# A change to a kernel

A Trainium2 kernel in Tile. Each change is traced through the code before it is run; then its result is given, and at the end why.

## The inputs

From the reference program:

~~~python
D_MODEL = 1024
BATCH = 1
SEQ = 128
DEPTH = 2
DEC_BATCH = 1
DEC_SEQ = 512
PAST_LEN = 128
GRID_W = 64
N_EVEN = (DEPTH + 1) // 2
N_ODD = DEPTH // 2
NA_HEADS = 8
NA_HEAD_DIM = 64
NA_WIDTH = NA_HEADS * NA_HEAD_DIM
NA_ROWS_MAX = 8
NA_COLS = 16
RPB_ROWS = 2 * NA_ROWS_MAX - 1
RPB_COLS = 2 * NA_COLS - 1
LRU_WIDTH = 512
LRU_BLOCKS = 8
LRU_BLOCK = LRU_WIDTH // LRU_BLOCKS
LRU_C = 8.0
CONV_WIDTH = 4
CONV_PAD_L = 2
CONV_PAD_R = 1
DIFF_HEADS = 8
DIFF_HEAD_DIM = 64
DIFF_WIDTH = DIFF_HEADS * 2 * DIFF_HEAD_DIM
EVEN_IN = 4 * NA_WIDTH + 2 * LRU_WIDTH
EVEN_OUT = NA_WIDTH + LRU_WIDTH
ODD_IN = 4 * DIFF_WIDTH
ROPE_BASE = 10000.0
Q_BLOCK = 128
EPS = 1e-6
NEG_INF = -1e30
kernel_name = 'hybrid_natten_rglru_diffattn_prefix_step'
~~~

The reference program's inputs, by name, type and shape:

~~~text
x_prompt: float32 [1, 128, 1024]
x_sample: float32 [1, 512, 1024]
c: float32 [1, 1024]
cache_na_k: float32 [1, 1, 128, 8, 64]
cache_na_v: float32 [1, 1, 128, 8, 64]
state_lru: float32 [1, 1, 2, 512]
cache_diff_k: float32 [1, 1, 128, 8, 128]
cache_diff_v: float32 [1, 1, 128, 8, 128]
c_ctx: float32 [1024]
e_norm: float32 [1, 1024]
e_ada_w: float32 [1, 1024, 3072]
e_ada_b: float32 [1, 3072]
e_w_in: float32 [1, 1024, 3072]
e_rpb: float32 [1, 8, 15, 31]
e_conv_w: float32 [1, 4, 512]
e_conv_b: float32 [1, 512]
e_lru_wa: float32 [1, 2, 8, 64, 64]
e_lru_ba: float32 [1, 2, 512]
e_lru_wx: float32 [1, 2, 8, 64, 64]
e_lru_bx: float32 [1, 2, 512]
e_lru_lam: float32 [1, 2, 512]
e_w_out: float32 [1, 1024, 1024]
o_norm: float32 [1, 1024]
o_ada_w: float32 [1, 1024, 3072]
o_ada_b: float32 [1, 3072]
o_w_in: float32 [1, 1024, 4096]
o_lq1: float32 [1, 64]
o_lk1: float32 [1, 64]
o_lq2: float32 [1, 64]
o_lk2: float32 [1, 64]
o_sub_g: float32 [1, 128]
o_w_out: float32 [1, 1024, 1024]
final_norm: float32 [1024]
~~~

## The kernel

This version passes the check below. Parts that the changes do not touch are left out, as marked.

~~~python
import heapq
import math
from contextlib import ExitStack
import numpy as np
import concourse.bass as bass
import concourse.tile as tile
from concourse import mybir
F32 = mybir.dt.float32
F32R = mybir.dt.float32r
BF16 = mybir.dt.bfloat16
AF = mybir.ActivationFunctionType
ALU = mybir.AluOpType
AX = mybir.AxisListType
PSUM = bass.MemoryType.PSUM
DRAM = bass.MemoryType.DRAM
D = 1024
KT = 8
LAT = 512
CTX = 128
TOK = LAT + CTX
HALF = TOK // 2
NB = LAT - HALF
XL = LAT + CTX + 4
CO = LAT + 4
EPS = 1e-6
NEG = -1e30
LAM_INIT = 0.8 - 0.6 * math.exp(-0.3)
# ... lines 28 to 35 stand in the diff
E1_LAG = (0.61, 2.33)
# ... lines 37 to 49 stand in the diff
OD_PV = (19.6, 22.14, 24.1)
OD_END = (24.9, 5.33, 25.66)
OD_LAG = (4.35, 5.89, 6.5, 0.45)
OD_CTX = (3.82, 1.94, 1.4)
OD_LAST = (19.0, 25.0, 27.76, 25.29, 24.9)
# ... lines 55 to 60 stand in the diff
    V, S, G, PE, SP = nc.vector, nc.scalar, nc.gpsimd, nc.tensor, nc.sync
    A, B = slice(0, 64), slice(64, 128)
    ROWS = (A, B)
    def sbuf(stack, name, **kw):
        return stack.enter_context(tc.tile_pool(name=name, bufs=1, reuse_waits="tile", **kw))
    class Psum:
        def __init__(self, stack, name, **bufs):
            self.pools = {
                tag: stack.enter_context(tc.tile_pool(name=f"{name}_{tag}", bufs=n, space=PSUM, reuse_waits="tile"))
                for tag, n in bufs.items()
            }
        def __call__(self, tag, name, shape=(128, 512)):
            return self.pools[tag].tile(list(shape), F32, tag=tag, name=name)
    const = ctx.enter_context(tc.tile_pool(name="const", bufs=1))
    main = ctx.enter_context(tc.tile_pool(name="main", bufs=1))
    wp = ctx.enter_context(tc.tile_pool(name="wp", bufs=3))
    dram = ctx.enter_context(tc.tile_pool(name="dram", bufs=1, space=DRAM))
    spill = dram.tile([5, 128, D], F32, tag="spill", name="spill")
    spill2 = dram.tile([5, 128, D], F32, tag="spill2", name="spill2")
    def cload(name, shape, eng=G):
        t = const.tile(list(shape), F32, tag=name, name=name)
        eng.dma_start(t, I[name])
        return t
    def split(hi, lo, src, lag=0.0, eng=V, done=None):
        S.copy(hi, src)
        after(lag, lambda: (eng.tensor_tensor(lo, src, hi.bitcast(F32), ALU.subtract), done and done()))
# ... lines 87 to 100 stand in the diff
                self.loaded += 1
        def split(self, n, lag=0.0):
            while self.done <= min(n, len(self.todo) - 1) and self.done != self.hold:
                self.load(self.done)
                src, shape, name, pool, bufs = self.todo[self.done]
                pool = self.pools.get(pool, pool) if isinstance(pool, str) else pool
                if callable(pool):
                    hi, lo = pool()
# ... lines 109 to 114 stand in the diff
                    split(hi[:, c], lo[:, c], st[:, c], lag, eng, lambda n=self.done: put("w", n))
                self.ready[self.done] = (hi, lo)
                self.done += 1
                self.load(self.done + 1)
        def get(self, n):
            self.split(n)
            need(("w", n))
            return self.ready[n]
        def ahead(self, n):
            z = self.phase
            self.split(n + 1, globals()["LAG_" + z][0])
            after(globals()["LAG_" + z][1], lambda: self.split(n + 2, globals()["LAG_" + z][0]))
    W = Weights()
    clock = {"now": None, "side": [], "n": 0}
    def at(pos, fn):
        clock["n"] += 1
        heapq.heappush(clock["side"], (pos, clock["n"], fn))
    def after(lag, fn):
        if clock["now"] is None or not lag:
            fn()
        else:
            at(clock["now"] + lag, fn)
    def run(fill, side=()):
        clock["now"] = 0.0
        for pos, fn in side:
            at(pos, fn)
        q = clock["side"]
# ... lines 142 to 146 left out
        while q:
            clock["now"], _, fn = heapq.heappop(q)
# ... lines 149 to 155 left out
    def put(*key):
        emitted[key] = emitted.get(key, 0) + 1
    def need(*keys, n=1):
        for key in keys:
            assert emitted.get(key, 0) >= n, key
# ... lines 161 to 167 left out
    SP.dma_start(cvec, I["cvec"])
# ... lines 169 to 178 left out
    S.activation(th, cvec, AF.Tanh, scale=0.5)
    sc = const.tile([128, KT, 32], F32, tag="csilu", name="csilu")
    V.scalar_tensor_tensor(sc, th, 1.0, cvec, ALU.add, ALU.mult)
# ... lines 182 to 186 left out
    u0, u1, u2, u3, ch, cn = (const.tile([128, 8], F32, tag=f"u{n}", name=f"u{n}") for n in range(6))
    def lru_consts():
        ops = [
# ... lines 190 to 192 left out
            lambda: V.tensor_scalar(u3, lam, -1.0, 0.0, ALU.mult, ALU.max),
# ... lines 194 to 197 left out
            lambda: V.memset(u2, 1.0 / 19.0),
        ]
        for n in range(8, -1, -1):
            ops += [lambda: V.tensor_tensor(u2, u2, u1, ALU.mult), lambda n=n: V.tensor_scalar_add(u2, u2, 1.0 / (2 * n + 1))]
        return ops + [
# ... lines 203 to 209 stand in the diff
    oT = main.tile([128, KT, TOK], F32, tag="oT", name="oT")
    def rms(xt, pool, name):
        junk = pool.tile([128, D], BF16, tag="junk", name="junk" + name)
        ssq = pool.tile([128, 1], F32, tag="ssq", name="ssq" + name, bufs=4)
        S.activation(junk, xt, AF.Square, accum_out=ssq)
        v = pool.tile([128, 1], F32, tag="var", name="var" + name, bufs=4)
        V.tensor_scalar(v, ssq, 1.0 / D, EPS, ALU.mult, ALU.add)
        r = pool.tile([128, 1], F32, tag="rstd", name="rstd" + name, bufs=4)
        G.tensor_tensor(r, v, mhalf, ALU.pow)
        return r
    xsrc = [I["xs"][128 * t : 128 * t + 128, :] for t in range(4)] + [I["xp"]]
    Vhl = [vp.tile([128, 8, 128], F32R, tag=f"Vhl{t}", name=f"Vhl{t}") for t in range(5)]
    Vc = vp.tile([128, 512], F32, tag="Vc", name="Vc")
    wv_id = [W.add(I["e_wv"][q], [128, 2, 512], f"wv{q}") for q in range(4)]
    xn = []
    def ada_load(L, j, pool, bufs):
        sts = []
        for q in range(2):
            st = pool.tile([128, 4, 256], F32, tag="ast", name=f"ast{L}{j}{q}", bufs=bufs)
            SP.dma_start(st, I[f"{L}_ada_w"][j, q])
            sts.append(st)
        return sts
    def ada_mod(L, j, sts):
# ... lines 233 to 238 left out
        S.copy(msb, pa[:, 0:256])
        return msb
    def ada_fin(L, j, msb, pre=None):
# ... lines 242 to 249 left out
        V.tensor_scalar(M[:, j, 0:2], p2[:, 0:2], adab[L][:, 2 * j : 2 * j + 1], None, ALU.add)
        V.tensor_scalar(M[:, j, 2:4], p2[:, 2:4], adab[L][:, 2 * j + 1 : 2 * j + 2], normg[L][:, j : j + 1], ALU.add, ALU.mult)
        return p2
    ast = {0: ada_load("e", 0, zp, 6)}
    for t in range(5):
        xt = zp.tile([128, D], F32, tag=f"x{t}", name=f"x{t}")
        SP.dma_start(xt, xsrc[t])
# ... lines 257 to 271 left out
        for _ in range(n):
# ... lines 273 to 297 left out
    def e0_v(j, tiles):
        wh, wl = W.get(wv_id[j // 2])
# ... lines 300 to 314 left out
    for j in range(KT):
        if j % 2 == 0:
            W.load(j // 2 + 1)
# ... lines 318 to 323 left out
        if j % 2 == 1 and j + 1 < KT:
            W.split(j // 2 + 1)
# ... lines 326 to 333 left out
    def wcol(wname, idx, name):
        return W.add(I[wname][idx], [128, KT, 128], name)
# ... lines 336 to 339 left out
            wid[f"q{i + 1}"] = wcol("e_w", i + 1, f"q{i + 1}")
            wid[f"k{i + 1}"] = wcol("e_w", 5 + i, f"k{i + 1}")
    for i in range(2):
        wid[f"gb{i}"] = wcol("e_w", 16 + i, f"gb{i}")
    order_e2 = [(w[:2], int(w[2])) for w in LRU_ORD.split()]
# ... lines 345 to 354 stand in the diff
        src = vps[t].rearrange("p (h d) -> p h d", d=64)
        S.copy(Vhl[t][:, :, 0:64], src)
        V.tensor_tensor(Vhl[t][:, :, 64:128], src, Vhl[t][:, :, 0:64].bitcast(F32), ALU.subtract)
    S.copy(Vc, vps[4])
    SP.dma_start(O["na_v"], Vc)
    e0.close()
    e1 = ExitStack()
    ep = sbuf(e1, "e1")
    ps = Psum(e1, "e1", pj=3, s=2, t=2, o=1)
    def proj(n, name, evac):
        cur = {}
        def task(hb, kt):
            if kt == 0:
                cur["ps"] = ps("pj", f"{name}_{hb}")
            wh, wl = W.get(n)
            c = slice(HALF * hb, HALF * hb + HALF)
            mm3(cur["ps"][:, 0:HALF], wh[:, kt], wl[:, kt], hT_hi[:, kt, c], hT_lo[:, kt, c], kt == 0, kt == KT - 1)
            if hb == 0 and kt == 1:
                W.ahead(n)
# ... lines 374 to 376 left out
    def proj_raw(pool, n, name, scale, tag, done):
        st = {}
        def evac(hb, pp):
# ... lines 380 to 382 left out
            else:
# ... lines 384 to 386 left out
                done(st["raw"], st["cx"])
        return proj(n, name, evac)
    def proj_silu(pool, n, name, done, out=None, tag="sgt"):
        st = {"sg": out}
        def evac(hb, pp):
            if hb == 0 and out is None:
# ... lines 393 to 395 left out
            V.scalar_tensor_tensor(st["sg"][:, HALF * hb : HALF * hb + HALF], t, 1.0, pp[:, 0:HALF], ALU.add, ALU.mult)
            if hb == 1:
                done(st["sg"])
# ... lines 399 to 412 left out
        tiles = [pool.tile([128, 2, n], F32R, tag=f"{name}{b}", name=f"{name}{b}") for b in range(2)]
# ... lines 414 to 436 left out
        st = pool.tile(list(shape), F32, tag=tag, name=name + "_st")
# ... lines 438 to 450 left out
    def window(k, t):
        w0, step = KEYS[t]
# ... lines 453 to 462 left out
    def biases(h):
# ... lines 464 to 470 left out
        ):
            src = rb[:, :, jj + 8 : jj + 8 + n].rearrange("p r j -> p j r")
            dst = Tm[:, kind, 8 * d0 : 8 * (d0 + n)].rearrange("p (j r) -> p j r", r=8)
# ... lines 474 to 482 left out
    def na_head(i, a, pos):
        h = 2 * i + a
        rows = ROWS[a]
        st = {"P": [], "rs": [], "T": {}}
# ... lines 487 to 524 left out
        def pv(gi):
# ... lines 526 to 534 left out
            for g in order:
                ph, pl = st["T"].pop(g)
                if g == 1:
                    parts = ((4, ob[:], slice(0, 512)),)
                elif g == 0:
                    parts = ((0, ob[:, 0:256], slice(0, 256)), (1, ob[:, 128:384], slice(256, 512)))
                else:
                    parts = ((2, ob[:, 256:512], slice(0, 256)),
# ... lines 543 to 560 left out
    def na_ctx(i, pos):
        st = {}
        def c1():
            st["p"], st["rs"], rest = ctx_scores(ep, pair[i]["qc"], pair[i]["kc"], f"e{i}", [ps("s", f"cs{i}{a}")[:, 0:128] for a in range(2)])
            rest()
        def c2():
            store_k(ep, pair[i]["kc"], f"e{i}", O["na_k"][:, 128 * i : 128 * i + 128], ps("t", f"ktpe{i}")[:, 0:128])()
# ... lines 568 to 570 left out
        def c3():
# ... lines 572 to 574 left out
            st["pT"] = ep.tile([128, 256], F32, tag="cpT", name=f"cpT{i}")
            S.copy(st["pT"], tp[:, 0:256])
        def c4():
# ... lines 578 to 582 left out
            V.scalar_tensor_tensor(oT[:, i, LAT:TOK], po[:, 0:128], 0.5, pair[i]["sg"][:, LAT:TOK], ALU.mult, ALU.mult)
        return [(pos + p, f) for p, f in zip(NC_POS, (c1, c2, c3, c4))]
    def q_done(i):
        def f(r, cx):
            pair.setdefault(i, {})["Q"] = Q2 = ep.tile([128, 2, LAT], F32R, tag="Q", name=f"Q{i}", bufs=2)
            after(E1_LAG[0], lambda: (stack_q(Q2, r), put("q", i)))
            pair[i]["qc"] = cx
        return f
    def k_done(i):
        def f(r, cx):
            pair[i]["KH"] = KH = ep.tile([128, 2, LAT], F32R, tag="KH", name=f"KH{i}", bufs=2)
            pair[i]["KL"] = KL = KLs[i % 2]
            after(E1_LAG[1], lambda: (stack_k(KH, KL, r), put("k", i)))
            pair[i]["kc"] = cx
        return f
    def q_fill(i):
        return proj_raw(ep, wid[f"q{i}"], f"q{i}", 0.125, "rq", q_done(i))
    def k_fill(i):
        return proj_raw(ep, wid[f"k{i}"], f"k{i}", 1.0, "rk", k_done(i))
    ada_st = {}
    def ada_fill(j):
        def a():
            ada_st["m"] = ada_mod("o", j, ada_st.pop(j))
            if j + 1 < KT:
                ada_st[j + 1] = ada_load("o", j + 1, ep, 2)
# ... lines 608 to 617 stand in the diff
        g, f = f[16:], f[:16]
        for n in range(2):
            a0, a1 = ada_fill(2 * i + n)
            ja, jb = 4, 10
            jb = max(ja, jb)
            f += g[16 * n : 16 * n + ja] + a0 + g[16 * n + ja : 16 * n + jb] + a1 + g[16 * n + jb : 16 * n + 16]
        start = now + E1_POS[i][0]
# ... lines 625 to 630 stand in the diff
        fill += f
    run(fill, side)
    e1.close()
    ev.close()
    eg = ExitStack()
# ... lines 636 to 638 left out
    lp = sbuf(e2, "e2")
# ... lines 640 to 642 left out
    for n in range(2):
        XB = lp.tile([128, XL + 4], F32, tag=f"XB{n}", name=f"XB{n}")
        G.memset(XB, 0.0)
        XBs.append(XB)
    HX = XL // 2
# ... lines 648 to 659 stand in the diff
            n, c0 = (HALF, 0) if hb == 0 else (NB, HALF // 8)
            dst = XB[:, 2 : 2 + LAT].rearrange("p (r c) -> p c r", c=64)[:, c0 : c0 + n // 8, :]
            S.copy(dst, pp[:, 0:n].rearrange("p (c r) -> p c r", r=8))
            if hb:
                S.copy(XB[:, CO + 2 : CO + 2 + CTX], pp[:, NB:HALF])
                xc = lp.tile([128, XL], F32, tag="xc", name=f"xc{i}", bufs=3)
                S.activation(xc, XB[:, 0:XL], AF.Identity, bias=convw[:, i, 4:5], scale=convw[:, i, 0:1])
                for k in range(1, 4):
                    V.scalar_tensor_tensor(xc, XB[:, k : k + XL], convw[:, i, k : k + 1], xc, ALU.mult, ALU.add)
                xh = lp.tile([128, XL], F32R, tag="xh", name=f"xh{i}", bufs=2)
                xl = lp.tile([128, XL], F32R, tag="xl", name=f"xl{i}", bufs=2)
                after(XB_LAG, lambda: (split(xh[:], xl[:], xc[:]), put("xs", i)))
                lru_st[i] = {"xc": xc, "xh": xh, "xl": xl}
        return proj(wid[f"xb{i}"], f"xb{i}", evac)
    def lru_gate(i, g):
# ... lines 675 to 682 stand in the diff
        for hb in range(2):
            c = slice(HX * hb, HX * hb + HX)
            mm3(pp[:, hb, 0:HX], gh[:, g], gl[:, g], st["xh"][:, c], st["xl"][:, c], True, True)
# ... lines 686 to 712 stand in the diff
        aa, hs, u = st["aa"], st["thr"], st["thi"]
        L, C = slice(0, LAT), slice(CO, CO + CTX)
        V.tensor_tensor_scan(hs[:, 0, L], aa[:, 0, L], u[:, 0, L], st0[:, i : i + 1], ALU.mult, ALU.add)
        V.tensor_tensor_scan(hs[:, 0, C], aa[:, 0, C], u[:, 0, C], 0.0, ALU.mult, ALU.add)
        def rev(x, s):
# ... lines 718 to 729 stand in the diff
        V.scalar_tensor_tensor(o, hs[:, 0, CO : CO + CTX], 0.5, o, ALU.mult, ALU.mult)
    held = {}
    def out_fill(wids, kts, items, prep, tmp, xout, name, hooks, hold=None):
        st = {}
        last = len(kts) - 1
        def mm(k, n):
            t, half = items[k]
            if n == 0:
# ... lines 738 to 740 left out
                if hold is None or t >= HOLD:
                    st["ps"] = ps("pj", f"op{name}{half}{t}")
                else:
# ... lines 744 to 746 left out
                    elif t >= 2 and hold == 0:
                        held.setdefault(t, []).append(ps("pj", f"op{half}{t}"))
                    st["ps"] = held[t][half]
            first, final = hold != 1 or t >= HOLD, hold != 0 or t >= HOLD
            hi, lo, x, G_ = st[k]
            wh, wl = W.get(wids[half][n // 2])
            mm3(st["ps"], hi(kts[n]), lo(kts[n]), wh[:, n % 2], wl[:, n % 2], n == 0 and first, n == last and final)
            if n == 1 and k + 2 < len(items):
                st[k + 2] = prep(*items[k + 2])
            if (k, n) in hooks:
                hooks[k, n]()
            if n == last and final:
                tm = tmp(k)
                V.tensor_tensor(tm, st["ps"], gate[:, t // 4, 512 * half : 512 * half + 512], ALU.mult)
                G_.tensor_tensor(x, x, tm, ALU.add)
                xout(t, half, x)
        return [(0.65, lambda k=k, n=n: mm(k, n)) for k in range(len(items)) for n in range(last + 1)]
    def gate_fill(L, out, pool, tag, bufs, gbufs=1):
        st = {}
        def load(half):
            if half == 0:
                st["bb"] = pool.tile([128, D], F32, tag="gbias", name=f"gbias{L}")
                SP.dma_start(st["bb"], I[f"{L}_ada_bg"].partition_broadcast(128))
            st[half] = []
            for q in range(4):
                t = pool.tile([128, 2, 512], F32, tag=tag, name=f"astg{L}{half}{q}", bufs=bufs)
                SP.dma_start(t, I[f"{L}_ada_g"][half, q])
                st[half].append(t)
# ... lines 775 to 796 left out
        return lambda: load(0), [[(1.84, lambda: mm(0))], [(0.86, lambda: bc(0))], [(1.84, lambda: mm(1))], [(0.86, lambda: bc(1))]]
    selb, selb_cp = load_r(lp, "lws", "selb", [128, 2, 128])
    selb_cp()
    le0, ge = gate_fill("e", lambda: gate, lp, "ast", 5)
    le0()
    xa = []
    def prep_a(t, half):
        if not xa:
            xa.append([x2[:, n] for x2 in (lp.tile([128, 2, 512], F32, tag=tag, name="xae" + tag) for tag in ("xa", "gbias")) for n in range(2)])
            xa.extend([None] * 5)
        c = slice(128 * t, 128 * t + 128)
        if half == 0:
            xa[1 + t] = lp.tile([128, 2, 4, 128], F32R, tag="ast", name=f"ooa{t}", bufs=5)
            split(xa[1 + t][:, 0], xa[1 + t][:, 1], oT[:, 0:4, c])
# ... lines 811 to 814 left out
        SP.dma_start(x, xsrc[t][:, 512 * half : 512 * half + 512])
        return (lambda kt: oo[:, 0, kt]), (lambda kt: oo[:, 1, kt]), x, (V if (1, 0, 1, 0, 0, 1, 1, 0, 0, 0)[2 * t + half] else G)
    def tmp_a(k):
        return lp.tile([128, 512], F32, tag=("gsh", "gsl")[k % 2], name=f"optmpae{k}")
    def xout_ea(t, half, x):
        after(E2_LAG[1], lambda: SP.dma_start(spill2[t, :, 512 * half : 512 * half + 512], x))
    hooks = {}
    for h in range(2):
        hooks[5 * h, 2] = lambda h=h: W.split(woa[h][0] + 2, E2_LAG[0])
        hooks[5 * h + 4, 2] = lambda h=h: W.split(woa[h][1] + 2, E2_LAG[0])
    fa = out_fill(woa, (0, 1, 2, 3), [(t, h) for h in range(2) for t in (*range(HOLD, 5), *range(HOLD))], prep_a, tmp_a, xout_ea, "ea", hooks, 0)
    W.phase = "E2"
# ... lines 827 to 830 left out
    xb_end[0] = sum(c for c, _ in fill) + 0.1
    parts = ge[:]
    for kind, i in order_e2[1:]:
        if kind == "oa":
            fill += fa[20 * i : 20 * i + 20]
            continue
        f = xb_fill(i) if kind == "xb" else gb_fill(i)
        for n in (0, 1):
            if parts:
                z = (7, 14)[n]
                f = f[:z] + parts.pop(0) + f[z:]
        fill += f
# ... lines 843 to 850 stand in the diff
            side += [(g + b, lambda i=i: lru_b(i))]
    run(fill, side)
    SP.dma_start(O["lru"], fin)
    e2.close()
    def cache_v(pr):
        W.add(I["df_cv"][:, 256 * pr : 256 * pr + 256], [128, 256], f"cv{pr}", lambda: (vt[pr]["h"][4], vt[pr]["l"][4]))
# ... lines 857 to 862 left out
    vt = {}
    vq = ExitStack()
    vp0 = sbuf(vq, "vq")
    v_alloc(vp0, 0)
    e3 = ExitStack()
# ... lines 868 to 873 stand in the diff
    cache_v(0)
    e3st = {}
    def prep_b(t, half):
        c = slice(512 * half, 512 * half + 512)
        if half == 0:
# ... lines 879 to 881 left out
            SP.dma_start(xt, spill2[t] if t >= HOLD else xsrc[t])
            split(oh[:], ol[:], oT[:, 4:8, 128 * t : 128 * t + 128])
            e3st[t] = (xt, oh, ol)
        xt, oh, ol = e3st[t]
        return (lambda kt: oh[:, kt - 4]), (lambda kt: ol[:, kt - 4]), xt[:, c], G
    def tmp_b(k):
        return op.tile([128, 512], F32, tag="optmp", name=f"optmpe{k}", bufs=2)
    def xout_eb(t, half, x):
        if half:
            after(E3_LAG[0], lambda: e3_norm(t))
    def e3_norm(t):
        xt = e3st[t][0]
        SP.dma_start(spill[t], xt)
# ... lines 895 to 899 left out
        after(E3_LAG[1], scale)
    def e3_h(t):
# ... lines 902 to 906 left out
        for kt in range(KT):
            src = tp[:, kt // 4, 128 * (kt % 4) : 128 * (kt % 4) + 128]
            if kt < 4 or kt == 7:
                S.activation(hf[:, kt], src, AF.Identity, bias=M[:, kt, v : v + 1], scale=M[:, kt, 2 + v : 3 + v])
            else:
                V.tensor_scalar(hf[:, kt], src, M[:, kt, 2 + v : 3 + v], M[:, kt, v : v + 1], ALU.mult, ALU.add)
        sl = slice(128 * t, 128 * t + 128)
        split(hT_hi[:, :, sl], hT_lo[:, :, sl], hf[:], E3_LAG[2], done=lambda: put("h", t))
    def v_mm(pr, t, q):
        if q == 0:
            vt["ps"] = ps("pj", f"ov{pr}{t}")
        if t == 1 and q == 1:
            W.ahead(wvo[pr][1 if pr else 0])
        pp = vt["ps"][:, 0:256]
        sl = slice(128 * t, 128 * t + 128)
        need(("h", t))
        wh, wl = W.get(wvo[pr][q // 2])
        for kt in (2 * q, 2 * q + 1):
            mm3(pp, hT_hi[:, kt, sl], hT_lo[:, kt, sl], wh[:, kt % 4], wl[:, kt % 4], kt == 0, kt == KT - 1)
        if q == 3:
            d = vt[pr]
            if t < 4:
                split(d["h"][t][:], d["l"][t][:], pp)
            else:
                S.copy(d["c"], pp)
                SP.dma_start(O["df_v"][:, 256 * pr : 256 * pr + 256], d["c"])
    def v_fill(pr):
        return [(0.66, lambda t=t, q=q: v_mm(pr, t, q)) for t in ((4, 0, 1, 2, 3) if pr else range(5)) for q in range(4)]
    gate_o = []
    def new_gate():
        if not gate_o:
# ... lines 938 to 944 stand in the diff
    side = [(E3_POS[t], lambda t=t: e3_h(t)) for t in range(5)]
    vf = v_fill(0)
    fill += vf
    for z, part in ((48, go[3]), (41, go[2]), (43, go[1]), (28, go[0]), (11, [(0.0, le0)])):
        fill[z:z] = part
    W.phase = "E3"
    run(fill, side)
# ... lines 952 to 958 left out
    SP.dma_start(ropes, I["rope"])
    subg = dp.tile([128, 1], F32, tag="subg", name="subg")
    G.dma_start(subg, I["sub_g"])
    lq = dp.tile([128, 4, 64], F32, tag="cp", name="lq")
    G.dma_start(lq, I["lq"])
# ... lines 964 to 967 left out
    def diff_consts():
        V.tensor_scalar(onesr, ident, 0.0, 1.0, ALU.mult, ALU.add)
        V.tensor_scalar_mul(subg, subg, 0.5 * (1.0 - LAM_INIT))
        V.tensor_tensor(ld, lq[:, 0:4:2], lq[:, 1:4:2], ALU.mult)
        V.tensor_reduce(le, ld, AX.X, ALU.add)
        S.activation(le, le, AF.Exp)
        V.tensor_tensor(nlam, le[:, 1:2], le[:, 0:1], ALU.subtract)
# ... lines 975 to 979 left out
    def rope(raw, name):
# ... lines 981 to 983 left out
        G.tensor_tensor(raw, raw, ropes[:, 0], ALU.mult)
        V.stream_shuffle(t3, t2, swap)
        G.tensor_tensor(raw, raw, t3, ALU.add)
# ... lines 987 to 1112 left out
    def split67(h, t):
        if not o67:
            o67.extend([vp0.tile([128, 2, 128], F32R, tag=f"V{x}{u}", name=f"o67{x}{u}") for x in "hl"] for u in range(5))
        hi, lo = o67[t]
# ... lines 1117 to 1142 left out
    def norm_tasks(h, pos):
        x = {}
        ts = range(5)
        def n1(qp):
# ... lines 1147 to 1165 left out
    def norm_last(part):
# ... lines 1167 to 1169 left out
        need(("end", 7, part), ("end", 7, 2))
        norm_a(7, ts, bp[:, 0], x)()
        def n2():
            norm_b(7, ts, x)
            after(NORM_LAG[3 + part], n3)
        def n3():
            bank = bp[:, 1, 0 : 128 * len(ts)]
            norm_c(bank, x, slice(0, 128 * len(ts)))
            for c, o in ((slice(256 * part, 256 * part + 256), 0), (slice(LAT, TOK), 256))[: 2 - part]:
                V.scalar_tensor_tensor(oT[:, 7, c], oT[:, 7, c], subg, bank[:, o : o + c.stop - c.start], ALU.mult, ALU.mult)
            put("dn", 7, part)
            for t in ts:
                split67(7, t)
        after(NORM_LAG[5 + part], n2)
    v_alloc(dp, 1)
    seq = [(c[0], int(c[1])) for c in "q0 k0 q1 k1 g0 v1 q2 k2 g1 q3 k3 g2 v2 q4 k4 g3 q5 k5 g4 v3 q6 k6 g5 q7 k7 g6 g7".split()]
    off = {"q": 0, "k": 8, "g": 16}
    for kind, n in seq:
        if kind == "v":
            wvo[n] = [W.add(I["o_wv"][n, q], [128, 4, 256], f"owv{n}{q}") for q in range(2)]
# ... lines 1190 to 1193 left out
    woa = [[W.add(I["o_wo"][half, q], [128, 2, 512], f"wooa{half}{q}", (lambda: tail) if half and not q else None)
# ... lines 1195 to 1198 left out
    wob = [[W.add(I["o_wo"][half, 3], [128, 2, 512], f"woob{half}", last_w if half else None)] for half in range(2)]
    xa = []
    def x_odd(t, half):
        return oT[:, t, 0:512] if half else xa[t]
    def prep_oa(t, half):
# ... lines 1204 to 1206 left out
        if half == 0:
            need(*(("dn", h) for h in range(6)))
            c = slice(128 * t, 128 * t + 128)
            split(hT_hi[:, 0:6, c], hT_lo[:, 0:6, c], oT[:, 0:6, c])
            if t == 4:
                xa.append(dp.tile([128, 512], F32, tag="xa4", name="xa4")[:])
        x = x_odd(t, half)
        SP.dma_start(x, spill[t, :, 512 * half : 512 * half + 512])
# ... lines 1215 to 1221 stand in the diff
        if kind == "g":
            def done(sg, n=n):
                hd[n]["sg"] = sg
            f = proj_silu(dp, wid[f"g{n}"], f"dg{n}", done, tag="t2")
# ... lines 1226 to 1234 left out
        now += sum(c for c, _ in f)
        mark[kind, n] = now
    hooks = {(0, 2): lambda: W.split(woa[1][0]), (4, 2): lambda: W.split(woa[1][1]), (4, 4): lambda: W.split(woa[1][2]),
             divmod(43, 6): lambda: W.split(wob[0][0]), divmod(53, 6): lambda: W.split(wob[1][0])}
    fill += out_fill(woa, range(6), [(t, h) for h in range(2) for t in range(5)], prep_oa, tmp_oa, lambda t, half, x: None, "oa", hooks)
    total = sum(c for c, _ in fill)
# ... lines 1241 to 1249 stand in the diff
        side += [(p + x, lambda h=h, t=2 * pp + n: combine(h, t)) for n, x in enumerate(OD_COMB)]
        side += [(p + x, lambda h=h, pp=pp, g=g: trans(h, pp, g)) for g, x in enumerate(OD_TR)]
        side += [(p + x, lambda h=h, pp=pp, g=g: pv(h, pp, g)) for g, x in enumerate(OD_PV)]
        side += [(p + OD_END[0], lambda h=h, pp=pp: head_end(h, pp))]
        if pp:
            side += ctx_tasks(h, p + OD_END[1])
            if h < 7:
                side += norm_tasks(h, p + OD_END[2])
    ssqs = dp.tile([128, 5, 2], F32, tag="ssqs", name="ssqs")
    obs = {}
    def ob_mm(t, half, kt):
        need(("67", kt, t))
# ... lines 1262 to 1267 left out
        hi, lo = o67[t]
        wh, wl = W.get(wob[half][0])
        mm3(obs[t][half], hi[:, kt - 6], lo[:, kt - 6], wh[:, kt - 6], wl[:, kt - 6], kt == 6, kt == 7)
        if kt == 7 and half:
            ob_out(t)
    def ob_out(t):
        if "fn" not in obs:
            obs["fn"] = dp.tile([128, 2, 512], F32, tag="Q", name="fn", bufs=2)
            SP.dma_start(obs["fn"], I["final_norm"].rearrange("(a n) -> a n", a=2).partition_broadcast(128))
        for half in range(2):
# ... lines 1278 to 1280 left out
            (V if (0, 1, 0, 1, 1, 1, 0, 1, 0, 1)[2 * t + half] else G).tensor_tensor(x, x, tm, ALU.add)
            junk = dp.tile([128, 512], BF16, tag="cp", name=f"junkf{t}{half}")
            S.activation(junk, x, AF.Square, accum_out=ssqs[:, t, half : half + 1])
        after(Y_LAG[t], lambda: y_out(t))
    def y_out(t):
        v = dp.tile([128, 1], F32, tag="var", name=f"varf{t}", bufs=2)
        V.tensor_tensor(v, ssqs[:, t, 0:1], ssqs[:, t, 1:2], ALU.add)
        V.tensor_scalar(v, v, 1.0 / D, EPS, ALU.mult, ALU.add)
        r = dp.tile([128, 1], F32, tag="rstd", name=f"rstdf{t}", bufs=2)
        G.tensor_tensor(r, v, mhalf, ALU.pow)
        after(Y_LAG[5], lambda: y_store(t, r))
    def y_store(t, r):
        for half in range(2):
# ... lines 1294 to 1304 left out
    W.phase = "O"
# ... lines 1306 to 1310 left out
def _layout(inp):
# ... lines 1312 to 1352 left out
    T = np.zeros((8, 16, 8, 8, 48), np.float32)
# ... lines 1354 to 1385 left out
    for half, pos in ((0, rows), (1, cols)):
# ... lines 1387 to 1395 left out
def build(arrays):
    import concourse.bacc as bacc
    nc = bacc.Bacc("TRN2", target_bir_lowering=False, num_devices=1, dynamic_dma_scratch_size=8192)
    I = {k: nc.dram_tensor(f"in_{k}", a.shape, mybir.dt.from_np(a.dtype), kind="ExternalInput").ap() for k, a in arrays.items()}
# ... lines 1400 to 1420 left out
~~~

## The check

Each version is built for the chip and then run in the instruction-level simulator with its race detector on. The run must end, and the outputs must be finite and agree with the reference within bounds. A version can fail by a data race, a semaphore race, a deadlock, NaN or inf, wrong values, a read of memory that it has not written, or a refusal by the build. The simulator fills memory that was never written with NaN and refuses most reads of bytes that still belong to an earlier tile. Tile gives a tile its slot at its first write; tiles of one tag take their slots in the order in which the code first writes them, while other ready work may be reordered; a deadlock over slots is found when the kernel is built.

## Change 1, to the kernel above

~~~diff
--- before.py
+++ after.py
@@ -28,8 +28,8 @@
 KINDS = (0, 1, 1, 2)
 KEYS = ((0, 64), (64, 128), (192, 128), (320, 64))
 LAG_E1 = (2.13, 0.0)
-LAG_E2 = (0.2, 3.75)
-LAG_E3 = (3.85, 1.06)
+LAG_E2 = (0.0, 4.36)
+LAG_E3 = (4.55, 1.39)
 LAG_O = (1.0, 0.98)
 POOL = {"E3": ("dq",), "O": ("dq", "dk", "dg", "owv")}
 LRU_ORD = "xb0 xb1 xb2 gb2 xb3 gb3 oa0 oa1"
@@ -37,13 +37,14 @@
 E1_POS = ((5.6, 9.37, 5.86, 9.32), (5.6, 8.65, 5.53, 9.8), (5.6, 9.94, 5.43, 8.71), (5.6, 7.76, 5.87, 9.64))
 NA_POS = ((0.57, 1.11, 2.07, 2.86, 3.64, 6.37, 7.05, 9.1, 8.8, 11.2, 11.3), (0.0, 1.2, 1.63, 2.96, 3.54, 6.2, 8.05, 9.79, 9.0, 11.2, 11.49))
 NC_POS = (0.0, 2.65, 3.88, 7.23)
-XB_LAG = 1.75
-E2_LAG = (0.84, 0.95)
-LRU_LAG = (2.22, 2.75, 4.76, 1.79)
-LRU_POS = ((5.43, 7.09, 12.95, 1.17, 4.57, 11.4), (9.56, 15.86, 22.29, 1.05, 4.52, 10.27), (22.46, 30.62, 40.4, 0.89, 4.71, 6.55), (36.01, 41.87, 45.82, 1.42, 5.01, 9.55))
-E3_POS = (13.96, 18.75, 24.98, 30.16, 35.55)
-E3_LAG = (2.41, 0.67, 2.35, 1.34, 1.21, 1.04, 1.0)
+XB_LAG = 2.23
+E2_LAG = (2.04, 5.04)
+LRU_LAG = (0.3, 2.62, 5.94, 2.69)
+LRU_POS = ((1.44, 7.17, 16.48, 1.26, 11.49, 7.14), (12.77, 13.27, 22.22, 1.4, 4.27, 17.31), (19.97, 29.92, 40.75, 0.75, 5.81, 4.98), (27.25, 34.76, 46.74, 0.0, 6.28, 11.78))
+E3_POS = (13.4, 18.74, 24.77, 30.09, 35.42)
+E3_LAG = (2.41, 0.66, 2.19, 3.69, 1.68, 0.39, 0.48)
 NORM_LAG = (2.48, 4.7, 6.0, 1.67, 3.15, 0.81, 0.71)
+OD_STEP = 13.0
 OD_SCORE = (0.0, 1.88, 4.14, 6.01)
 OD_COMB = (6.24, 10.33)
 OD_TR = (14.63, 18.01, 21.14)
@@ -55,6 +56,10 @@
 Y_LAG = (1.24, 1.82, 0.66, 4.7, 2.87, 4.68)
 OD_DT = (0.47, 0.0, 0.06, 0.16, 0.0, 0.0, 0.0, 0.0, 0.0, 0.0, 0.0, -0.23, 0.28, -0.29, 0.0, 0.0)
 HOLD = 2
+EARLY_LAG = (8.46, 0.92, 1.0)
+EARLY_POS = ((5.4, 8.46, 16.0), (3.43, 13.56, 16.4), (3.0, 14.38, 12.44), (2.99,))
+EARLY_BUFS = 2
+LRU_POOL = ((0, 0, 1), (0, 0, 1), (0, 0, 1), (0, 0, 0))
 KORD = (0, 2, 4, 6, 1, 3, 5, 7)
 def body(ctx, tc, I, O):
     nc = tc.nc
@@ -87,14 +92,19 @@
     class Weights:
         def __init__(self):
             self.todo, self.staged, self.ready, self.loaded, self.done, self.hold = [], {}, {}, 0, 0, None
-            self.pools = {}
+            self.pools, self.parts = {}, {}
             self.phase = "E1"
         def add(self, src, shape, name, pool=None, bufs=None):
             self.todo.append((src, shape, name, pool or wp, bufs))
             return len(self.todo) - 1
+        def late(self, name, shape, pool=None, bufs=None):
+            return self.add(None, shape, name, pool, bufs)
         def load(self, n):
             while self.loaded <= min(n, len(self.todo) - 1, self.done + 1):
                 src, shape, name, _, _ = self.todo[self.loaded]
+                if src is None:
+                    self.loaded += 1
+                    continue
                 st = wp.tile(list(shape), F32, tag="wst", name=name + "_st", bufs=2)
                 SP.dma_start(st, src)
                 self.staged[self.loaded] = st
@@ -109,6 +119,15 @@
                 else:
                     hi = pool.tile(list(shape), F32R, tag="whi", name=name + "_hi", bufs=bufs)
                     lo = pool.tile(list(shape), F32R, tag="wlo", name=name + "_lo", bufs=bufs)
+                if src is None:
+                    need(("early", name))
+                    for dst, x in zip((hi, lo), self.parts[name]):
+                        SP.dma_start(dst[:].bitcast(F32), x)
+                    put("w", self.done)
+                    self.ready[self.done] = (hi, lo)
+                    self.done += 1
+                    self.load(self.done + 1)
+                    continue
                 st = self.staged.pop(self.done)
                 eng = G if name.rstrip("0123456789") in POOL.get(self.phase, ()) else V
                 for c in range(2) if self.done == 0 else (slice(None),):
@@ -203,7 +222,7 @@
             lambda: V.scalar_tensor_tensor(u2, u2, 2.0, u0, ALU.mult, ALU.mult),
             lambda: V.tensor_tensor(u3, u3, u2, ALU.add),
             lambda: V.tensor_scalar_mul(ch, u3, -4.0),
-            lambda: V.tensor_scalar_mul(cn, u3, 4.0),
+            lambda: V.tensor_scalar_mul(cn, u3, 2.0),
         ]
     hT_hi = main.tile([128, KT, TOK], F32R, tag="hT_hi", name="hT_hi")
     hT_lo = main.tile([128, KT, TOK], F32R, tag="hT_lo", name="hT_lo")
@@ -345,10 +364,10 @@
     woa = []
     for kind, i in order_e2:
         if kind == "oa":
-            woa.append([W.add(I["e_wo"][i, q], [128, 2, 512], f"woea{i}{q}") for q in range(2)])
+            woa.append([W.late(f"woea{i}{q}", [128, 2, 512]) for q in range(2)])
         else:
             wid[f"{kind}{i}"] = wcol("e_w", (12 if kind == "xb" else 16) + i, f"{kind}{i}")
-    wob = [[W.add(I["e_wo"][half, 2 + q], [128, 2, 512], f"woeb{half}{q}", *(("op", 2) if half else ())) for q in range(2)] for half in range(2)]
+    wob = [[W.late(f"woeb{half}{q}", [128, 2, 512], *(("op", 2) if half else ())) for q in range(2)] for half in range(2)]
     W.hold = wob[1][0]
     W.ahead(3)
     for t in range(4):
@@ -608,10 +627,30 @@
         return [(0.92, a)], [(0.25, lambda: ada_fin("o", j, ada_st["m"]))]
     def gb_fill(i):
         return proj_silu(ep if i < 2 else lp, wid[f"gb{i}"], f"gb{i}", lambda sg: None, oT[:, 4 + i])
+    early = [(I["lru_w"][2 * n : 2 * n + 2].rearrange("i p g n -> p i g n"), [128, 2, 4, 128], f"lw{n}") for n in range(2)]
+    early += [(I["e_wo"][i, 2 * x + q], [128, 2, 512], f"woe{'ab'[x]}{i}{q}") for x in range(2) for i in range(2) for q in range(2)]
+    ehis = [oT[:, k : k + 2].rearrange("p a b -> p (a b)")[:, 0:1024].bitcast(F32R) for k in (4, 6)]
+    def early_split(n, p):
+        src, shape, name = early[n]
+        ehi = ehis[n % 2]
+        W.parts[name] = [dram.tile(shape, F32, tag=f"{name}_{x}", name=f"{name}_{x}") for x in "hl"]
+        flat = [p.rearrange("p a b c -> p (a b c)" if len(shape) == 4 else "p a b -> p (a b)") for p in W.parts[name]]
+        st = {}
+        def load():
+            st["w"] = ep.tile([128, 1024], F32, tag="est", name=f"est{n}", bufs=EARLY_BUFS)
+            SP.dma_start(st["w"], src if len(shape) == 4 else src.rearrange("p a b -> p (a b)"))
+        def low():
+            V.tensor_tensor(st["w"][:].bitcast(F32R), st["w"], ehi.bitcast(F32), ALU.subtract)
+        def store():
+            put("early", name)
+            SP.dma_start(flat[0], ehi.bitcast(F32))
+            SP.dma_start(flat[1], st["w"])
+        return [(p - EARLY_LAG[0], load), (p, lambda: S.copy(ehi, st["w"])), (p + EARLY_LAG[1], low), (p + EARLY_LAG[2], store)]
     fill = q_fill(0) + k_fill(0)
     side = [(6.0, caches), (7.0, lambda: ada_st.update({0: ada_load("o", 0, ep, 2)})), (8.0, lambda: biases(0))]
     side += [(1.0 + 0.8 * n, op) for n, op in enumerate(lru_consts())]
     now = sum(c for c, _ in fill)
+    n_early = 0
     for i in range(4):
         f = proj_silu(ep, wid[f"ga{i}"], f"ga{i}", lambda sg, i=i: pair[i].update(sg=sg))
         f += q_fill(i + 1) + k_fill(i + 1) if i < 3 else gb_fill(0) + gb_fill(1)
@@ -625,6 +664,9 @@
         side += [(start, lambda h=2 * i + 1: biases(h))]
         side += na_head(i, 0, start) + na_head(i, 1, start + E1_POS[i][1])
         side += na_ctx(i, start + E1_POS[i][2])
+        for p in EARLY_POS[i]:
+            side += early_split(n_early, start + p)
+            n_early += 1
         if i < 3:
             side += [(start + E1_POS[i][3], lambda h=2 * i + 2: biases(h))]
         now += sum(c for c, _ in f)
@@ -648,12 +690,13 @@
     lru_st = {}
     lw = {}
     def lru_w(i):
-        st = lp.tile([128, 4, 128], F32, tag="lws", name=f"lws{i}")
-        SP.dma_start(st, I["lru_w"][i])
+        need(("early", f"lw{i // 2}"))
         hi = lp.tile([128, 4, 128], F32R, tag="lwh", name=f"lwh{i}", bufs=2)
         lo = lp.tile([128, 4, 128], F32R, tag="lwl", name=f"lwl{i}", bufs=2)
         lw[i] = (hi, lo)
-        return lambda: (split(hi[:], lo[:], st[:]), put("lw", i))
+        for dst, x in zip((hi, lo), W.parts[f"lw{i // 2}"]):
+            SP.dma_start(dst[:].bitcast(F32), x[:, i % 2])
+        put("lw", i)
     def xb_fill(i):
         XB = XBs[i % 2]
         def evac(hb, pp):
@@ -675,8 +718,8 @@
         st = lru_st[i]
         d, q = g // 2, g % 2
         if g == 0:
-            st["thr"] = lp.tile([128, 2, XL], F32, tag="thr", name=f"thr{i}", bufs=2)
-            st["thi"] = lp.tile([128, 2, XL], F32, tag="thi", name=f"thi{i}", bufs=2)
+            st["thr"] = lp.tile([128, 2, XL], F32, tag="thr", name=f"thr{i}", bufs=3)
+            st["thi"] = lp.tile([128, 2, XL], F32, tag="thi", name=f"thi{i}", bufs=3)
         need(("xs", i), ("lw", i))
         gh, gl = lw[i]
         pp = ps("g", f"g{i}{g}", (128, 2, 512))
@@ -686,27 +729,27 @@
         dst = st["thi"] if q else st["thr"]
         S.activation(dst[:, d].rearrange("p (a n) -> p a n", a=2), pp[:, :, 0:HX], AF.Tanh, scale=0.5,
                      bias=lb[:, 4 * i + g : 4 * i + g + 1])
+        put("g", i)
     def lru_a(i):
+        need(("g", i), n=4)
         st = lru_st[i]
         thr, thi, xc = st["thr"], st["thi"], st["xc"]
         st["aa"] = aa = lp.tile([128, 2, XL], F32, tag="aa", name=f"aa{i}", bufs=2)
-        st["ss"] = ss = lp.tile([128, 2, XL], F32, tag="ss", name=f"ss{i}")
         for d in range(2):
             k = 4 * d + i
             S.activation(aa[:, d], thr[:, d], AF.Exp, bias=ch[:, k : k + 1], scale=ch[:, k : k + 1])
             S.activation(thr[:, d], thr[:, d], AF.Tanh, bias=cn[:, k : k + 1], scale=cn[:, k : k + 1])
             V.scalar_tensor_tensor(thi[:, d], thi[:, d], 1.0, xc, ALU.add, ALU.mult)
-        for d in range(2):
-            G.tensor_tensor(ss[:, d], aa[:, d], aa[:, d], ALU.mult)
-        after(LRU_LAG[0], lambda: (V.scalar_tensor_tensor(thr, ss, 1.0, thr, ALU.add, ALU.mult), put("la", i)))
+        put("la", i)
     def lru_b(i):
         for j in (i - 1, i):
             need(("la", j))
             S.activation(lru_st[j]["thr"], lru_st[j]["thr"], AF.Sqrt, scale=0.25)
         for j in (i - 1, i):
-            thr, thi = lru_st[j]["thr"], lru_st[j]["thi"]
+            thr, thi, aa = lru_st[j]["thr"], lru_st[j]["thi"], lru_st[j]["aa"]
+            V.scalar_tensor_tensor(thr, aa, 1.0, thr, ALU.add, ALU.mult)
             for d in range(2):
-                (V if ((1, 0), (0, 0), (1, 0), (0, 0))[j][d] else G).tensor_tensor(thi[:, d], thi[:, d], thr[:, d], ALU.mult)
+                (G if LRU_POOL[j][d] else V).tensor_tensor(thi[:, d], thi[:, d], thr[:, d], ALU.mult)
             after(LRU_LAG[1 + j - i + 1], lambda j=j: lru_c(j))
     def lru_c(i):
         st = lru_st[i]
@@ -718,12 +761,12 @@
             return x[:, 1, s][:, ::-1]
         V.tensor_tensor_scan(rev(hs, L), rev(aa, L), rev(u, L), st0[:, 4 + i : 5 + i], ALU.mult, ALU.add)
         V.tensor_tensor_scan(rev(hs, C), rev(aa, C), rev(u, C), 0.0, ALU.mult, ALU.add)
+        (G if LRU_POOL[i][2] else V).tensor_tensor(u[:, 0], hs[:, 0], hs[:, 1], ALU.add)
         G.tensor_copy(fin[:, i : i + 1], hs[:, 0, CO + CTX - 1 : CO + CTX])
         G.tensor_copy(fin[:, 4 + i : 5 + i], hs[:, 1, CO : CO + 1])
-        G.tensor_tensor(hs[:, 0], hs[:, 0], hs[:, 1], ALU.add)
         at(max(clock["now"] + LRU_LAG[3], gb_end[i]), lambda: lru_d(i))
     def lru_d(i):
-        hs = lru_st[i]["thr"]
+        hs = lru_st[i]["thi"]
         o = oT[:, 4 + i, 0:LAT].rearrange("p (c r) -> p r c", r=8)
         V.scalar_tensor_tensor(o, hs[:, 0, 0:LAT].rearrange("p (r c) -> p r c", c=64), 0.5, o, ALU.mult, ALU.mult)
         o = oT[:, 4 + i, LAT:TOK]
@@ -843,8 +886,8 @@
         (gb_end if kind == "gb" else xb_end)[i] = sum(c for c, _ in fill) + 0.1
     side = []
     for i in range(4):
-        w0, w1, g, n1, a, b = LRU_POS[i]
-        side += [(w0, lambda i=i: lw.update({("s", i): lru_w(i)})), (w1, lambda i=i: lw[("s", i)]())]
+        w0, _, g, n1, a, b = LRU_POS[i]
+        side += [(w0, lambda i=i: lru_w(i))]
         side += [(g + n1 * n, lambda i=i, n=n: lru_gate(i, n)) for n in range(4)]
         side += [(g + a, lambda i=i: lru_a(i))]
         if i % 2:
@@ -868,6 +911,7 @@
     op = sbuf(e3, "e3")
     M = MT["o"]
     W.pools["op"], W.hold = op, None
+    W.split(wob[1][0])
     wvo = {0: [W.add(I["o_wv"][0, q], [128, 4, 256], f"owv0{q}") for q in range(2)]}
     wid["q0"] = wcol("o_w", 0, "dq0")
     wid["k0"] = wcol("o_w", 8, "dk0")
@@ -938,7 +982,7 @@
             gate_o.append(gp.tile([128, 2, D], F32, tag="gate", name="gate_o"))
         return gate_o[0]
     le0, go = gate_fill("o", new_gate, op, "ast", 4, 2)
-    hooks = {(0, 0): lambda: W.split(wob[1][0], E3_LAG[3]), (0, 2): lambda: W.split(wob[1][1], E3_LAG[4]),
+    hooks = {(0, 2): lambda: W.split(wob[1][1], E3_LAG[4]),
              (3, 1): lambda: W.split(wvo[0][0], E3_LAG[5]), (9, 3): lambda: W.split(wvo[0][1], E3_LAG[6])}
     items = [(0, 0), (1, 0), (0, 1), (1, 1)] + [(t, h) for t in (2, 3, 4) for h in range(2)]
     fill = out_fill(wob, (4, 5, 6, 7), items, prep_b, tmp_b, xout_eb, "eb", hooks, 1)
@@ -1215,7 +1259,6 @@
         return (lambda kt: hT_hi[:, kt, 128 * t : 128 * t + 128]), (lambda kt: hT_lo[:, kt, 128 * t : 128 * t + 128]), x, G
     def tmp_oa(k):
         return dp.tile([128, 512], F32, tag=("t2", "t3")[k % 2], name=f"optmpoa{k}")
-    STEP = 13.0
     fill, mark = [], {}
     now = 0.0
     for kind, n in seq:
@@ -1241,9 +1284,9 @@
     side = []
     T = []
     for h in range(8):
-        T.append(max(mark["k", h] + OD_LAG[2], T[-1] + STEP + OD_DT[2 * h] if T else 0.0))
-        T.append(T[-1] + STEP + OD_DT[2 * h + 1])
-    T.append(T[-1] + STEP)
+        T.append(max(mark["k", h] + OD_LAG[2], T[-1] + OD_STEP + OD_DT[2 * h] if T else 0.0))
+        T.append(T[-1] + OD_STEP + OD_DT[2 * h + 1])
+    T.append(T[-1] + OD_STEP)
     for k in range(16):
         h, pp, p, q = k // 2, k % 2, T[k], T[k + 1]
         side += [(p + x, lambda h=h, t=2 * pp + n // 2, a=n % 2: score(h, t, a)) for n, x in enumerate(OD_SCORE)]
~~~

### Trace

1. The diff, hunk by hunk.
   - Lags and positions for E2 and E3 change; `EARLY_*`, `LRU_POOL` and `OD_STEP` are added.
   - `Weights`: `late` entries (src None) are filled by two SP DMAs from DRAM tiles in `W.parts`.
   - `cn` scale goes from 4.0 to 2.0.
   - `woea`, `woeb` become late entries.
   - E1: ten `early_split` jobs use tag `est` (2 x 4 KiB), parts of `oT[:, 4:8]`, and DRAM tiles.
   - `lru_w` loads `lwh`/`lwl` by DMA.
   - `thr`/`thi` go to 3 buffers; `ss` goes; `lru_a`, `lru_b`, `lru_c`, `lru_d` are reworked.
   - E3: `W.split(wob[1][0])` moves ahead of the run.
   - `STEP` becomes `OD_STEP`, same value.

2. Names and counts. `early` holds 2 + 2*2*2 = 10 jobs; `EARLY_POS` has 3+3+3+1 = 10. The names are `lw0`, `lw1`, `woea00`..`woea11`, `woeb00`..`woeb11`. Late names `woea{i}{q}` and `woeb{half}{q}` match, and `I["e_wo"][i, 2 * x + q]` equals the removed sources for x = 0 and 1. `put("early", name)` and `need(("early", name))` use the same key. E1's run empties its heap (`while q`), so every key exists before E2. Could E1 split a late entry? The last E1 weight is gb1, whose `ahead` reaches n+2 = xb1, which is not late. Closed.

3. Do the `ehis` views collide with live `oT` data? View 0 is the first 1024 of the 1280 columns of `oT[:, 4:6]`; view 1 lies in `oT[:, 6:8]`. In E1, heads and context write k = 0..3, and gb0/gb1 write k = 4, 5 during i=3. The last job on view 0 is n=8, stored at start2 + 13.44 = now2 + 19.04. gb0's first evacuation follows i=2's 48 tasks, i=3's 16 ga tasks and 8 gb tasks: 72 tasks plus ada costs of 2.34. With 960 streamed columns per task (about 0.4) that is beyond now2 + 30. The task cost line is left out, but only a cost under 0.24 would reverse the order. Job 9 uses view 1, and gb2/gb3 write there in E2. Closed.

4. Order inside the views and `est`. Each job emits load p-8.46, hi p, low p+0.92, store p+1.0. With a spacing near 22, starts s0, s1, s2:
   - View 0 jobs: 0 (s0+5.4), 2 (s0+16), 4 (s1+13.56), 6 (s2+3.0), 8 (s2+12.44). Each store precedes the next hi.
   - View 1 jobs: 1, 3, 5, 7 (s2+14.38), 9. The same holds.
   - `est` loads go 0..6, 8, 7, 9, since 12.44 precedes 14.38. Load 2 at s0+7.54 follows store 0 at s0+6.4; load 8 at s2+3.98 follows store 5; load 7 at s2+5.92 follows store 6 at s2+4.0.
   
   Views are per job, so the swap of 7 and 8 exchanges no data.

5. Operands. `low` writes `st["w"]` in place over the same elements as F32R, by `tensor_tensor`. The Trainium skill's VectorE page gives that instruction no 2-port mode, so the half-split in-place hazard does not arise. Both stores are F32 to F32, and loads go into `dst[:].bitcast(F32)`, so no DMA casts; the DMA page makes a cast SWDGE-only, and SP is HWDGE. The values were rounded by the S copy and V subtract before storage. The `lw` load pairs a [128, 1024] destination with a [128, 2, 4, 128] source: equal counts and equal flat order (i, g, n), which `x[:, i % 2]` reads back as [128, 4, 128]. Whether the builder takes the differing ranks, or a DMA as producer of an F32R operand, is not shown; this stays a risk.

6. Arithmetic. With x = 4*u3*(1+t), aa = exp(-x) = a. Before: tanh(x)(1+a^2) = 1-a^2. Now cn = 2*u3 gives tanh(x/2) = (1-a)/(1+a). Sqrt with 0.25 gives 0.5*sqrt((1-a)/(1+a)), and `(aa + 1) * thr` gives 0.5*sqrt(1-a^2). The same quantity; `cn` appears only in `lru_a`. Closed.

7. E2 schedule.
   - Gates 0: 16.48, 17.74, 19.0, 20.26; a(0) 27.97.
   - Gates 1: 22.22..26.42; a(1) 26.49; b(1) 39.53; c(0) 42.15; c(1) 45.47; d(0) 44.84; d(1) 48.16.
   - Gates 2: 40.75..43.0; a(2) 45.73.
   - Gates 3: all 46.74, in push order; a(3) 53.02; b(3) 58.52.
   
   Each `need(("g", i), n=4)` holds (26.42 < 26.49 is the tightest). `thr3`/`thi3` at 46.74 reuse the slots of 0, last read by d(0) at 44.84. `aa2` at 45.73 follows c(0) and c(1). With xb ends near 6.5, 16, 25 and 38 plus 2.23, `xs` precedes the gates.

8. `lwh` has two slots, and `lru_w(2)` is emitted at 19.97, before gate (0,3) at 20.26, which still reads `lwh0`. Is that a deadlock? The DMA for `lwh2` must wait for gate (0,3). That gate needs `lwh0`, `xh0`, `thi0` and a `g` bank, none of which waits for `lwh2`, and no earlier PE work reads `lwh2`. The waiting load is on SP and the gate is on PE, so the ready gate can go first. No cycle. `lru_w(3)` at 27.25 follows gate (1,3) at 26.42. Closed.

9. `lru_c` and `lru_d`. `u[:, 0] = hs0 + hs1` comes after all four scans have read `u`; gap columns 512..515 were filled by the gates (2*322 = 644) and are finite. `lru_d` scales `hs[:, 0]` in context by 0.5, now from `thi`; consistent. `fin` still reads `thr`, unmodified.

10. Weight queue. In E2, hook (0,2) fills woea10 and (4,2) fills woea11 after woea00's last use at (4,1). `W.hold` stops at `wob[1][0]`. In E3 `W.pools["op"]` is set before `W.split(wob[1][0])`, and hook (0,2) still supplies `wob[1][1]`. `load` steps over late entries, and `split` continues before the pop, so `staged` is never popped for one.

11. The lag of `xout_ea` grows to 5.04. Six x pieces share four views, by an index in omitted lines. If taken in turn, piece 4 loads at (4,1), 17*0.65 = 11.05, and piece 0 stores near 1.95 + 5.04 = 6.99. In turn, that is safe; the index itself is not visible.

12. E3. norm(0) at about 7.15 + 2.41, scale +0.66, h(0) at 13.4. t=4: about 27.2 + 3.07 = 30.3 against 35.42. `put("h", 4)` at 37.61 against V tasks for t=4 near 42. Closed.

13. Space: e1 gains 8192 bytes; E2 gains 2*5152 - 5152 - 1024 = 4128. Neither total can be formed from the printed lines.

14. Weighing: no fault follows from the printed lines. The riskiest new access is the staging in `oT[:, 4:6]`, closed by gb0's place behind the ga tasks of i=3. Residual risks are the rank mismatch, F32R data arriving by DMA, the x index and space. The forecast is a pass.

Verdict before the run: it passes the check (chance of passing: 75 in 100).

### Result

The version passed the check. It also gave the right result on a Trainium2 chip.

## Why change 1 passed

A near version deadlocked:

~~~text
DeadlockException: Deadlock detected!
Tile est2_1284 (needed by I-1285, InstDMACopy from kernel.py::639) is waiting for a slot of tag 'est' of pool 'e1' (bufs=1); all of that tag's slots are held by est1_1131.
Tile pt12_1413 (needed by I-1414, InstMatmult from kernel.py::538) is waiting for a slot of tag 't' of pool 'e1_t' (bufs=2); all of that tag's slots are held by pt10_1355, pt11_1390.
If the tiles on a line above must be live at the same time, raise bufs= for their tag or give some of them another tag.
  line 1446, in kernel: nc = build(arrays)
  line 1440, in build: with tile.TileContext(nc) as tc, ExitStack() as ctx:
~~~

From that version to this one (the hunks that bear on the fault; 9 others are left out):

~~~diff
--- before.py
+++ after.py
@@ -56,7 +57,7 @@
 OD_DT = (0.47, 0.0, 0.06, 0.16, 0.0, 0.0, 0.0, 0.0, 0.0, 0.0, 0.0, -0.23, 0.28, -0.29, 0.0, 0.0)
 HOLD = 2
-EARLY_LAG = (4.0, 0.9, 2.5)
-EARLY_POS = ((2.0, 10.5, 15.0), (2.0, 10.5, 15.0), (2.0, 10.5, 15.0), (2.0,))
-EARLY_BUFS = 1
+EARLY_LAG = (8.46, 0.92, 1.0)
+EARLY_POS = ((5.4, 8.46, 16.0), (3.43, 13.56, 16.4), (3.0, 14.38, 12.44), (2.99,))
+EARLY_BUFS = 2
 LRU_POOL = ((0, 0, 1), (0, 0, 1), (0, 0, 1), (0, 0, 0))
 KORD = (0, 2, 4, 6, 1, 3, 5, 7)
~~~

The place most likely to break was slot reuse of tag `est`. Each tile is taken by a load DMA on SP and is last read by a store DMA on SP.

The near version had one slot, `EARLY_LAG = (4.0, 0.9, 2.5)` and positions 2.0, 10.5, 15.0. Its third job loads at start+15.0-4.0 = start+11.0; the times that follow also count from start. Its second job subtracts at 11.4 and stores at 13.0. So `est2`'s first write is emitted while `est1` still has two accesses to come. The message names that pair: `est2_1284` waits, `est1_1131` holds the only slot. Likely the store sat behind the waiting load on SP. The stalled `pt12_1413` is likely a consequence, as the message names no link.

Here `EARLY_BUFS = 2` lets `est2` take `est0`'s slot: that store is emitted at s0+6.4, before the load at s0+7.54. The later loads also follow the store two takes back if the pair starts are far enough apart. The closest cases across pairs, loads 6 and 9, need successive starts more than 20.02 and 18.91 apart, which left-out task costs set. `EARLY_BUFS = 2` alone is not run.

The deciding rule comes from the check's statement and the message: a tile gets its slot at its first write, and a cycle over slots is found at build.

The trace in hindsight. The forecast was right. Step 4 decided it: "Load 2 at s0+7.54 follows store 0 at s0+6.4" puts the load after the last store of the tile whose slot it takes, which the near version did not do: there `est2` loads at start+11.0, before `est1`'s store at start+13.0. Step 4 left loads 6 and 9 unchecked against stores 4 and 8.

Step 3 is false in "72 tasks plus ada costs of 2.34": `a0` of i=3 is placed after four gb0 tasks and adds 0.92 before the first evacuation, giving 3.26. The bound falls to about 0.22 per task, so the closure stands.

Step 7 is false in "a(2) 45.73": that adds 4.98, the offset for `lru_b`, where `g + a` is 40.75 + 5.81 = 46.56. `aa2` still follows c(0) and c(1), so its conclusion stands.

Steps 3 and 4 rested on the left-out task cost, step 7 on guessed xb ends, and step 11 on the left-out index. The pass settles step 5's doubt over ranks and F32R by DMA, step 13's space and step 11's reuse for this version.

To carry over. When a change under `tc.manual_schedule()` stages data through a small tile tag with the load and the store on the same DMA queue, list the emission positions and check that each load that reuses a slot comes after the holder's last store.
